# Routing matmuls moved to other PSUM banks and into the first expert's up-projection, and the closing norm and store split into column halves

A Trainium2 kernel in raw Bass, reviewed for correctness before it was run.

## The reference

~~~python
import math
import jax, jax.numpy as jnp
from jax import lax
import numpy as np
D_MODEL = 1024
BATCH = 1
SEQ = 256
DEPTH = 1
ATT_HEADS = 8
HEAD_DIM = 64
ATT_WIDTH = ATT_HEADS * HEAD_DIM
MOBA_BLOCK = 256
MOBA_TOPK = 3
MOBA_QCHUNK = 32
REL_BUCKETS = 32
REL_MAX_DIST = 128
SSM_WIDTH = D_MODEL // 2
SSM_GROUP = 16
SSM_GROUPS = SSM_WIDTH // SSM_GROUP
SSM_STATE = 64
DT_MIN = 1e-3
DT_MAX = 1e-1
N_BRANCH = 2
IN_WIDTH = 3 * ATT_WIDTH + SSM_WIDTH + N_BRANCH * D_MODEL
N_EXPERTS = 32
TOP_K = 4
D_FF = D_MODEL
SWIGLU_ALPHA = 1.702
SWIGLU_LIMIT = 7.0
MOE_BLOCK = 256
RMS_EPS = 1e-6
N_MOD = 6
kernel_name = "hybrid_s5_moba_moe_adaln_block"
def rms_norm(x, g):
    xf = x.astype(jnp.float32)
    y = xf * lax.rsqrt(jnp.mean(xf * xf, axis=-1, keepdims=True) + RMS_EPS)
    return (y * g.astype(jnp.float32)).astype(x.dtype)
def rel_bucket(dist):
    n = jnp.maximum(dist, 0)
    max_exact = REL_BUCKETS // 2
    nf = jnp.maximum(n, 1).astype(jnp.float32)
    large = max_exact + (jnp.log(nf / max_exact) / math.log(REL_MAX_DIST / max_exact)
                         * (REL_BUCKETS - max_exact)).astype(jnp.int32)
    large = jnp.minimum(large, REL_BUCKETS - 1)
    return jnp.where(n < max_exact, n, large)
def s5_ssm(u, a_re, a_im, log_dt, b_re, b_im, c_re, c_im, d_skip):
    bsz, s, _ = u.shape
    f32 = jnp.float32
    uf = u.astype(f32).reshape(bsz, s, SSM_GROUPS, SSM_GROUP)
    lam_re = jnp.minimum(a_re.astype(f32), -1e-4)
    lam_im = a_im.astype(f32)
    dt = jnp.exp(log_dt.astype(f32))[:, None]
    mag = jnp.exp(lam_re * dt)
    lb_re = mag * jnp.cos(lam_im * dt)
    lb_im = mag * jnp.sin(lam_im * dt)
    n_re = lb_re - 1.0
    n_im = lb_im
    den = lam_re * lam_re + lam_im * lam_im
    z_re = ((n_re * lam_re + n_im * lam_im) / den)[..., None]
    z_im = ((n_im * lam_re - n_re * lam_im) / den)[..., None]
    br = b_re.astype(f32)
    bi = b_im.astype(f32)
    bb_re = z_re * br - z_im * bi
    bb_im = z_re * bi + z_im * br
    bu_re = jnp.einsum('bsgc,gpc->bsgp', uf, bb_re)
    bu_im = jnp.einsum('bsgc,gpc->bsgp', uf, bb_im)
    a_re_s = jnp.broadcast_to(lb_re, (1, s, SSM_GROUPS, SSM_STATE))
    a_im_s = jnp.broadcast_to(lb_im, (1, s, SSM_GROUPS, SSM_STATE))
    def combine(e1, e2):
        ar1, ai1, br1, bi1 = e1
        ar2, ai2, br2, bi2 = e2
        return (ar2 * ar1 - ai2 * ai1,
                ar2 * ai1 + ai2 * ar1,
                ar2 * br1 - ai2 * bi1 + br2,
                ar2 * bi1 + ai2 * br1 + bi2)
    _, _, x_re, x_im = lax.associative_scan(combine, (a_re_s, a_im_s, bu_re, bu_im), axis=1)
    y = (jnp.einsum('bsgp,gcp->bsgc', x_re, c_re.astype(f32))
         - jnp.einsum('bsgp,gcp->bsgc', x_im, c_im.astype(f32)))
    y = y.reshape(bsz, s, SSM_WIDTH) + d_skip.astype(f32) * uf.reshape(bsz, s, SSM_WIDTH)
    return y.astype(u.dtype)
def moba_attention(q, k, v, rel_bias):
    bsz, s, h, hd = q.shape
    f32 = jnp.float32
    nb = -(-s // MOBA_BLOCK)
    sp = nb * MOBA_BLOCK
    pad = ((0, 0), (0, sp - s), (0, 0), (0, 0))
    qh = jnp.pad(q, pad).transpose(0, 2, 1, 3) * (hd ** -0.5)
    kb = jnp.pad(k, pad).transpose(0, 2, 1, 3).reshape(bsz, h, nb, MOBA_BLOCK, hd)
    vb = jnp.pad(v, pad).transpose(0, 2, 1, 3).reshape(bsz, h, nb, MOBA_BLOCK, hd)
    k_mean = jnp.mean(kb.astype(f32), axis=3)
    gate = jnp.einsum('bhsd,bhnd->bhsn', qh.astype(f32), k_mean)
    q_blk = jnp.arange(sp) // MOBA_BLOCK
    gate = jnp.where(jnp.arange(nb)[None, :] < q_blk[:, None], gate, -jnp.inf)
    n_sel = min(MOBA_TOPK, nb)
    _, sel = lax.top_k(gate, n_sel)
    n_chunks = sp // MOBA_QCHUNK
    q_c = qh.reshape(bsz, h, n_chunks, MOBA_QCHUNK, hd).transpose(2, 0, 1, 3, 4)
    sel_c = sel.reshape(bsz, h, n_chunks, MOBA_QCHUNK, n_sel).transpose(2, 0, 1, 3, 4)
    b_ix = jnp.arange(bsz)[:, None, None, None]
    h_ix = jnp.arange(h)[None, :, None, None]
    h_ix5 = jnp.arange(h)[None, :, None, None, None]
    offs = jnp.arange(MOBA_BLOCK)
    def chunk(args):
        ci, qc, sc = args
        q_pos = ci * MOBA_QCHUNK + jnp.arange(MOBA_QCHUNK)
        own = (ci * MOBA_QCHUNK) // MOBA_BLOCK
        k_sel = kb[b_ix, h_ix, sc]
        v_sel = vb[b_ix, h_ix, sc]
        s_sel = jnp.einsum('bhqd,bhqnjd->bhqnj', qc, k_sel).astype(f32)
        kpos = sc[..., None] * MOBA_BLOCK + offs
        bias_sel = rel_bias[rel_bucket(q_pos[:, None, None] - kpos), h_ix5]
        s_sel = jnp.where((sc < own)[..., None], s_sel + bias_sel, -jnp.inf)
        k_own = lax.dynamic_index_in_dim(kb, own, axis=2, keepdims=False)
        v_own = lax.dynamic_index_in_dim(vb, own, axis=2, keepdims=False)
        kpos_own = own * MOBA_BLOCK + offs
        bias_own = rel_bias[rel_bucket(q_pos[:, None] - kpos_own[None, :])].transpose(2, 0, 1)
        s_own = jnp.einsum('bhqd,bhjd->bhqj', qc, k_own).astype(f32) + bias_own
        s_own = jnp.where(kpos_own[None, :] <= q_pos[:, None], s_own, -jnp.inf)
        logits = jnp.concatenate(
            [s_sel.reshape(bsz, h, MOBA_QCHUNK, n_sel * MOBA_BLOCK), s_own], axis=-1)
        p = jax.nn.softmax(logits, axis=-1)
        p_sel = p[..., :n_sel * MOBA_BLOCK].reshape(bsz, h, MOBA_QCHUNK, n_sel, MOBA_BLOCK)
        p_own = p[..., n_sel * MOBA_BLOCK:]
        out = (jnp.einsum('bhqnj,bhqnjd->bhqd', p_sel.astype(v_sel.dtype), v_sel)
               + jnp.einsum('bhqj,bhjd->bhqd', p_own.astype(v_own.dtype), v_own))
        return out
    out = lax.map(chunk, (jnp.arange(n_chunks), q_c, sel_c))
    out = out.transpose(1, 0, 3, 2, 4).reshape(bsz, sp, h, hd)
    return out[:, :s]
def hybrid_mixer(h, rel_bias, w_in, a_re, a_im, log_dt, b_re, b_im, c_re, c_im, d_skip,
                 w_glu, w_ssm_out, w_att_out, w_out):
    bsz, s, d = h.shape
    proj = h @ w_in
    q, k, v, u, g_att, g_ssm = jnp.split(
        proj, [ATT_WIDTH, 2 * ATT_WIDTH, 3 * ATT_WIDTH, 3 * ATT_WIDTH + SSM_WIDTH,
               3 * ATT_WIDTH + SSM_WIDTH + D_MODEL], axis=-1)
    heads = (bsz, s, ATT_HEADS, HEAD_DIM)
    att = moba_attention(q.reshape(heads), k.reshape(heads), v.reshape(heads), rel_bias)
    att = att.reshape(bsz, s, ATT_WIDTH) @ w_att_out
    y = jax.nn.gelu(s5_ssm(u, a_re, a_im, log_dt, b_re, b_im, c_re, c_im, d_skip))
    glu_v, glu_g = jnp.split(y @ w_glu, 2, axis=-1)
    ssm = (glu_v * jax.nn.sigmoid(glu_g)) @ w_ssm_out
    merged = jax.nn.sigmoid(g_att) * att + jax.nn.sigmoid(g_ssm) * ssm
    return merged @ w_out
def moe_ffn(h, w_router, b_router, w1, b1, w2, b2):
    bsz, s, d = h.shape
    t = bsz * s
    xt = h.reshape(t, d)
    logits = (xt @ w_router + b_router).astype(jnp.float32)
    top_val, top_idx = lax.top_k(logits, TOP_K)
    gates = jax.nn.softmax(top_val, axis=-1)
    tk = t * TOP_K
    e_flat = top_idx.reshape(tk)
    tok_flat = jnp.arange(tk, dtype=jnp.int32) // TOP_K
    w_flat = gates.reshape(tk)
    order = jnp.argsort(e_flat)
    e_sorted = e_flat[order]
    tok_sorted = tok_flat[order]
    w_sorted = w_flat[order]
    counts = jnp.bincount(e_flat, length=N_EXPERTS)
    starts = jnp.cumsum(counts) - counts
    padded = (counts + MOE_BLOCK - 1) // MOE_BLOCK * MOE_BLOCK
    pad_ends = jnp.cumsum(padded)
    pad_starts = pad_ends - padded
    dest = pad_starts[e_sorted] + (jnp.arange(tk) - starts[e_sorted])
    n_blocks = tk // MOE_BLOCK + N_EXPERTS
    p_rows = n_blocks * MOE_BLOCK
    buf_tok = jnp.zeros((p_rows,), jnp.int32).at[dest].set(tok_sorted)
    buf_w = jnp.zeros((p_rows,), jnp.float32).at[dest].set(w_sorted)
    block_e = jnp.minimum(
        jnp.searchsorted(pad_ends, jnp.arange(n_blocks) * MOE_BLOCK, side='right'), N_EXPERTS - 1)
    xb = xt[buf_tok].reshape(n_blocks, MOE_BLOCK, d)
    def expert_block(args):
        xblk, e = args
        gu = xblk @ w1[e] + b1[e]
        g, up = gu[:, :D_FF], gu[:, D_FF:]
        g = jnp.minimum(g, SWIGLU_LIMIT)
        up = jnp.clip(up, -SWIGLU_LIMIT, SWIGLU_LIMIT)
        act = (up + 1.0) * g * jax.nn.sigmoid(SWIGLU_ALPHA * g)
        return act @ w2[e] + b2[e]
    yb = lax.map(expert_block, (xb, block_e)).reshape(p_rows, d)
    out = jnp.zeros((t, d), yb.dtype).at[buf_tok].add(yb * buf_w[:, None].astype(yb.dtype))
    return out.reshape(bsz, s, d)
def setup_inputs(seed: int = 0) -> dict:
    key = jax.random.key(seed)
    ks = iter(jax.random.split(key, 32))
    f32 = jnp.float32
    L, D, G, P, C = DEPTH, D_MODEL, SSM_GROUPS, SSM_STATE, SSM_GROUP
    def nrm(shape, scale):
        return jax.random.normal(next(ks), shape, f32) * scale
    return {
        "x": nrm((BATCH, SEQ, D), 1.0),
        "c": nrm((BATCH, D), 1.0),
        "rel_bias": nrm((REL_BUCKETS, ATT_HEADS), 0.5),
        "w_ada": nrm((L, D, N_MOD * D), 0.5 * D ** -0.5),
        "b_ada": nrm((L, N_MOD * D), 0.02),
        "g_pre_mix": 1.0 + nrm((L, D), 0.05),
        "g_post_mix": 1.0 + nrm((L, D), 0.05),
        "g_pre_ffn": 1.0 + nrm((L, D), 0.05),
        "g_post_ffn": 1.0 + nrm((L, D), 0.05),
        "w_in": nrm((L, D, IN_WIDTH), D ** -0.5),
        "ssm_a_re": -0.5 + nrm((L, G, P), 0.01),
        "ssm_a_im": math.pi * jnp.arange(P, dtype=f32)[None, None, :] + nrm((L, G, P), 0.01),
        "ssm_log_dt": jax.random.uniform(next(ks), (L, G), f32,
                                         minval=math.log(DT_MIN), maxval=math.log(DT_MAX)),
        "ssm_b_re": nrm((L, G, P, C), (2 * C) ** -0.5),
        "ssm_b_im": nrm((L, G, P, C), (2 * C) ** -0.5),
        "ssm_c_re": nrm((L, G, C, P), (2 * P) ** -0.5 * 4.0),
        "ssm_c_im": nrm((L, G, C, P), (2 * P) ** -0.5 * 4.0),
        "ssm_d": nrm((L, SSM_WIDTH), 1.0),
        "w_glu": nrm((L, SSM_WIDTH, 2 * SSM_WIDTH), SSM_WIDTH ** -0.5),
        "w_ssm_out": nrm((L, SSM_WIDTH, D), SSM_WIDTH ** -0.5),
        "w_att_out": nrm((L, ATT_WIDTH, D), ATT_WIDTH ** -0.5),
        "w_out": nrm((L, D, D), D ** -0.5),
        "w_router": nrm((L, D, N_EXPERTS), D ** -0.5),
        "b_router": nrm((L, N_EXPERTS), 0.01),
        "w_exp_in": nrm((L, N_EXPERTS, D, 2 * D_FF), D ** -0.5),
        "b_exp_in": nrm((L, N_EXPERTS, 2 * D_FF), 0.01),
        "w_exp_out": nrm((L, N_EXPERTS, D_FF, D), D_FF ** -0.5),
        "b_exp_out": nrm((L, N_EXPERTS, D), 0.01),
    }
def reference(x, c, rel_bias, w_ada, b_ada, g_pre_mix, g_post_mix, g_pre_ffn, g_post_ffn,
              w_in, ssm_a_re, ssm_a_im, ssm_log_dt, ssm_b_re, ssm_b_im, ssm_c_re, ssm_c_im,
              ssm_d, w_glu, w_ssm_out, w_att_out, w_out, w_router, b_router,
              w_exp_in, b_exp_in, w_exp_out, b_exp_out):
    cond = jax.nn.silu(c)
    for l in range(DEPTH):
        mod = cond @ w_ada[l] + b_ada[l]
        sh1, sc1, gt1, sh2, sc2, gt2 = [m[:, None, :] for m in jnp.split(mod, N_MOD, axis=-1)]
        h = rms_norm(x, g_pre_mix[l]) * (1.0 + sc1) + sh1
        y = hybrid_mixer(h, rel_bias, w_in[l], ssm_a_re[l], ssm_a_im[l], ssm_log_dt[l],
                         ssm_b_re[l], ssm_b_im[l], ssm_c_re[l], ssm_c_im[l], ssm_d[l],
                         w_glu[l], w_ssm_out[l], w_att_out[l], w_out[l])
        x = x + gt1 * rms_norm(y, g_post_mix[l])
        h = rms_norm(x, g_pre_ffn[l]) * (1.0 + sc2) + sh2
        y = moe_ffn(h, w_router[l], b_router[l], w_exp_in[l], b_exp_in[l],
                    w_exp_out[l], b_exp_out[l])
        x = x + gt2 * rms_norm(y, g_post_ffn[l])
    return x
_drawn_inputs = setup_inputs
def setup_inputs(seed=0):
    import zlib
    import numpy as np
    out = dict(_drawn_inputs(seed))
    spreads = {}
    factors = {'g_post_ffn': 4.236,
     'ssm_a_re': 6.972,
     'b_router': 4.014,
     'b_exp_in': 8.0,
     'b_exp_out': 8.0}
    for name, (base, spread) in spreads.items():
        noise = np.random.default_rng([zlib.crc32(name.encode()), seed]).standard_normal(out[name].shape)
        drawn = base * np.exp(spread * noise) if base else spread * noise
        out[name] = __import__('jax').numpy.asarray(drawn.astype(out[name].dtype))
    for name, factor in factors.items():
        out[name] = (out[name] * factor).astype(out[name].dtype)
    return out
~~~

## The kernel before

This version passed the check below.

Parts that the change does not touch are left out, as marked.

~~~python
from contextlib import ExitStack
import math
import numpy as np
import concourse.bass as bass
from concourse import mybir
F32 = mybir.dt.float32
F32R = mybir.dt.float32r
I32 = mybir.dt.int32
U32 = mybir.dt.uint32
ALU = mybir.AluOpType
ACT = mybir.ActivationFunctionType
AX = mybir.AxisListType.X
P = 128
D = 1024
T = 256
TT = T // P
KD = D // P
HEADS, HD = 8, 64
AW = HEADS * HD
SW = D // 2
KS = SW // P
GROUPS, GC, GP = 32, 16, 64
ST = GROUPS * GP // P
BUCKETS, MAX_DIST = 32, 128
NE, TOPK, FF = 32, 4, 1024
CAP = {"F": 96, "B": P, "H": P // 2, "Q": P // 4}
UNIT = P // 2
LIMIT, ALPHA = 7.0, 1.702
EPS = 1e-6
MASKED = -1.0e30
NOWHERE = 1000.0
GELU_C = math.sqrt(2.0 / math.pi)
ROUND = 12582912.0
C_ID, C_ONE, C_TRI, C_IOTA = 0, P, 2 * P, 3 * P
C_EVEN = 4 * P
C_ODD = C_EVEN + 1
C_KEY = C_ODD + 1
C_KEYC = C_KEY + NE
C_E = C_KEYC + 1
C_RANK = C_E + 1
C_HALF = C_RANK + NE
C_DIAG = C_HALF + P
C_HOT = C_DIAG + NE
N_HOT = 2 * T - 1
C_N = C_HOT + N_HOT
MIX = ["sc1a", "sh1a", "u", "sc1b", "sh1b", "q", "gt1a", "k", "gt1b", "v", "sh2a", "sh2b", "sc2a", "sc2b",
       "ga0", "ga1", "gs0", "gs1", "gt2a", "glu", "gt2b", "ao", "so", "wo0", "wo1"]
ADA = ["sc1a", "sh1a", "sc1b", "sh1b", "gt1a", "gt1b", "sh2a", "sh2b", "sc2a", "sc2b", "gt2a", "gt2b"]
ADA_BANK = [6, 7, 6, 7, 6, 7, 0, 1, 2, 3, 0, 1]
COLUMNS = [n for n, name in enumerate(ADA) if name[:2] in ("sc", "sh")]
FIRST_ROW = ADA.index("gt1a")
ADA_ROW = {n: 2 * ["sh1", "sc1", "gt1", "sh2", "sc2", "gt2"].index(n[:3]) + (n[3] == "b") for n in ADA}
MIX_SLOTS = 4
PW = 4096
GATHERS = ["F", "QQHH", "HHH", "QBQ", "HHH", "QBQ", "HHH", "QBQ", "HHH", "QBQ", "HQQ"]
KIND = "".join(GATHERS)
FIRST_OF = [sum(map(len, GATHERS[:g])) for g in range(len(GATHERS) + 1)]
GROUP_OF = [g for g, kinds in enumerate(GATHERS) for _ in kinds]
assert len(KIND) == NE and KIND[0] == "F"
WIDTH = [sum(CAP[k] for k in kinds) for kinds in GATHERS]
COLUMN = [sum(CAP[KIND[q]] for q in range(FIRST_OF[GROUP_OF[p]], FIRST_OF[GROUP_OF[p] + 1])
              if "FBHQ".index(KIND[q]) < "FBHQ".index(KIND[p]) or (KIND[q] == KIND[p] and q < p)) for p in range(NE)]
XE_W = max(WIDTH)
BY_SIZE = [p for kind in "FBHQ" for p in range(NE) if KIND[p] == kind]
N_BIG, N_HALF = KIND.count("B"), KIND.count("H")
SLOTS = 15
SLOT_W = 2048
SLOT_AT = [8, 9, 10, 11, 2, 3, 4, 5, 6, 7, 0, 1, 12, 13, 14]
# ... lines 69 to 71 left out
ROUNDS = parts(0)
FIRST_ROUNDS = len(ROUNDS)
ROUNDS_AT = {p: [] for p in range(NE)}
# ... lines 75 to 80 left out
THROUGH = [sum(r[0] <= g for r in ROUNDS) for g in range(len(GATHERS))]
PICKS = [p + (p > 0) for p in range(NE + 1)]
CHUNK = [sum(2 if q in "FB" else 1 for q in KIND[:p]) for p in range(NE + 1)]
LOADS = [(0, "in", k) for k in range(8)] + [(0, "out", k) for k in range(4)] + [(1, "in", k) for k in range(8)]
# ... lines 85 to 87 left out
LOAD = {what: n for n, what in enumerate(LOADS)}
USED = [n for n, load in enumerate(LOADS) if load[0] == 0 and load[1] == "in"]
# ... lines 90 to 92 left out
SLOT_OF = list(range(SLOTS))
for n in range(SLOTS, len(LOADS)):
    SLOT_OF.append(SLOT_OF[USED[n - SLOTS]])
NTH = [SLOT_OF[:n + 1].count(SLOT_OF[n]) for n in range(len(LOADS))]
PASSES = -(-(T - CAP["Q"]) // UNIT)
FILLS = []
# ... lines 99 to 106 left out
FILL = {(name, b): f for f, (name, b, _) in enumerate(FILLS)}
# ... lines 108 to 147 left out
def build(nc, x, c, rel_bias, w_ada, b_ada, g_pre_mix, g_post_mix, g_pre_ffn, g_post_ffn, w_in,
# ... lines 149 to 152 left out
    with ctx:
        def sb(name, shape, dt=F32):
            return ctx.enter_context(nc.sbuf_tensor(name, shape, dt))
        def sem(name):
            return ctx.enter_context(nc.semaphore(name))
# ... lines 158 to 167 left out
        with ExitStack() as mixer:
            ring = mixer.enter_context(nc.sbuf_tensor("ring", [P, MIX_SLOTS + 2, PW], F32))
            work = mixer.enter_context(nc.sbuf_tensor("work", [P, 19712], F32))
# ... lines 171 to 184 left out
        psum = ctx.enter_context(nc.psum_tensor("psum", [P, 8, 512], F32))
# ... lines 186 to 221 left out
        BT = btct[:, 0:1024].rearrange("p (r j s) -> p r j s", r=2, j=4)
        CT = btct[:, 1024:2048].rearrange("p (r j s) -> p r j s", r=2, j=4)
# ... lines 224 to 420 left out
        def _(sp):
            def source(name):
# ... lines 423 to 435 left out
                return w_in[0][:, col:col + 512], 8
            sp.dma_start(cst[:, :], const[:, 0:C_HOT]).then_inc(const_in, 16)
            for a in range(TT):
                sp.dma_start(xs[:, a, :], x[0, a * P:(a + 1) * P, :]).then_inc(x_in, 16)
            for n, name in enumerate(MIX):
                s = n % MIX_SLOTS
                if name == "q":
                    sp.dma_start(hot, const[0:BUCKETS + 1, C_HOT:C_HOT + N_HOT]).then_inc(b_rows_in, 16)
                    for r, b in enumerate((ssm_b_re, ssm_b_im)):
                        sp.dma_start(b_in[:, r, :, :], b[0].rearrange("(s a) p c -> (a p) s c", a=2)).then_inc(param_in, 16)
                    for r, cc in enumerate((ssm_c_re, ssm_c_im)):
                        sp.dma_start(c_in[:, r, :, :], cc[0].rearrange("(j g) c p -> (g c) j p", j=4)).then_inc(param_in, 16)
                if name == "sh2a":
                    sp.wait_ge(bias_out, 16)
                    sp.dma_start(bias_rows[:, :, 0:N_HOT],
                                 bias_line.rearrange("h (o n) -> h o n", o=1).broadcast_to([HEADS, P, N_HOT])
                                 ).then_inc(bias_out, 16)
                if n >= MIX_SLOTS:
                    before = MIX[n - MIX_SLOTS]
                    if before in ADA:
                        sp.wait_ge(ada_part, ADA.index(before) + 1)
                    else:
                        sp.wait_ge(fill_done, used_up(n - MIX_SLOTS))
                src, k = source(name)
                sp.dma_start(slot(s, k), src.rearrange("(k p) n -> p k n", p=P)).then_inc(slot_in[s], 16)
            def load(n, e):
                _, which, k = LOADS[n]
                if n >= SLOTS:
                    sp.wait_ge(*freed(USED[n - SLOTS]))
                sp.dma_start(slot_w(SLOT_OF[n]), moe_source(e, which, k)).then_inc(w_in_sem[SLOT_OF[n]], 16)
            sp.wait_ge(x_ready, 8)
            first = slice(0, 1)
            for n in range(4):
                load(n, first)
            for name, s in (("ao", 1), ("so", 2), ("wo0", 3), ("wo1", 0)):
                assert MIX.index(name) % MIX_SLOTS == s
                sp.wait_ge(fill_done, used_up(MIX.index(name)))
                n = SLOT_AT.index(2 * s)
                load(n, first)
                load(n + 1, first)
            sp.wait_ge(order_ready, 1)
            sp.wait_ge(x1_ready, 2 * TT)
            expert_at = {}
            for n in range(12, len(LOADS)):
                p = LOADS[n][0]
                if p and p not in expert_at:
                    expert_at[p] = bass.ds(sp.value_load(order[0:1, p:p + 1], min_val=0, max_val=NE - 1), 1)
                load(n, expert_at[p])
            sp.wait_ge(route_ready, 1)
            more = sp.value_load(flag[0:1, 0:1], min_val=0, max_val=1)
            with sp.If(more > 0):
                with sp.Fori(0, PASSES * NE) as f:
                    sp.wait_ge(x_done, f + 1)
                    e = bass.ds(sp.value_load(order[0:1, bass.ds(f, 1)], min_val=0, max_val=NE - 1), 1)
                    for s in range(12):
                        which, k = ("in", s) if s < 8 else ("out", s - 8)
                        sp.dma_start(slot_w(s), moe_source(e, which, k)).then_inc(w_in_sem[s], 16)
            for a in range(TT):
                sp.wait_ge(out_ready, a + 1)
                sp.dma_start(out[0, a * P:(a + 1) * P, :], xs[:, a, :]).then_inc(stored, 16)
            sp.wait_ge(stored, 16 * TT)
        @block.gpsimd
        def _(pool):
            G = Steps(pool, g_step)
            gtt = pool.tensor_tensor
            def gchain(ins):
                G.do(ins)
                G.settle()
            gchain(pool.memset(relb, MASKED))
            pool.dma_start(relb[0:BUCKETS, :], rel_bias).then_inc(relb_ready, 16)
            gchain(pool.memset(nhalf, -0.5))
            def root(n, bias):
                gchain(pool.tensor_scalar(ms[:, n:n + 1], ss[:, n:n + 1], 1.0 / D, bias, ALU.mult, ALU.add))
                gtt(rstd[:, n:n + 1], ms[:, n:n + 1], nhalf[:, 0:1], ALU.pow).then_inc(rstd_ready, 1)
            for n in range(TT):
                pool.wait_ge(squares, n + 1)
                root(n, EPS)
            G.do(pool.memset(tab_c[:, :, 0:1], 1.0))
# ... lines 514 to 538 left out
            for n in range(8):
# ... lines 540 to 551 left out
                gchain(gtt(t3, zr3, tsn, ALU.mult))
                gtt(xi3, xi3, t3, ALU.add).then_inc(x_ready, 1)
                pool.wait_ge(x_ready, n + 1)
            pool.dma_start(row_g2, broadcast(g_post_ffn, 0, D)).then_inc(g_post_in, 16)
            pool.wait_ge(y_done, 8)
            for h in range(2):
# ... lines 558 to 572 left out
            for a in range(TT):
                pool.dma_start(xs[:, a, :], x[0, a * P:(a + 1) * P, :]).then_inc(x_again, 16)
            for h in range(2):
                low = slice((2 * h + 1) * NE, (2 * h + 2) * NE)
                gtt(b1_hl[low, :], b1_raw[low, :], b1_hl[low, :].bitcast(F32), ALU.subtract).then_inc(b1_ready, 1)
            pool.wait_ge(b1_ready, 2)
            for n in range(TT):
                pool.wait_ge(squares, TT + 2 * n + 1)
                gchain(pool.tensor_scalar(ss[:, n:n + 1], ss_y[:, 2 * n:2 * n + 1], 1.0 / D, 4.0 * EPS, ALU.mult, ALU.add))
                pool.wait_ge(squares, TT + 2 * n + 2)
                gchain(pool.tensor_scalar(ms[:, n:n + 1], ss_y[:, 2 * n + 1:2 * n + 2], 1.0 / D, ss[:, n:n + 1], ALU.mult, ALU.add))
                gtt(rstd[:, n:n + 1], ms[:, n:n + 1], nhalf[:, 0:1], ALU.pow).then_inc(rstd_ready, 1)
                pool.wait_ge(x1_squares, n + 1)
                root(n, EPS)
            for n in range(TT):
                pool.wait_ge(squares, 3 * TT + n + 1)
                root(n, EPS)
        @block.tensor
        def _(pe):
            def arrive(name):
                n = MIX.index(name)
                pe.wait_ge(slot_in[n % MIX_SLOTS], 16 * (n // MIX_SLOTS + 1))
                return n % MIX_SLOTS
            def free_bank(f):
                if f >= 2:
                    who, count = emptied(f - 2)
                    pe.wait_ge(emptied_sem[who], count)
                return bank[4 + f % 2]
            pe.wait_ge(const_in, 16)
            pe.wait_ge(vec_in, 160)
            pe.wait_ge(vrow_ready, 1)
            pe.transpose(bank[3][:, 0:108], vrow[0:108, :], ident[0:108, 0:108]).then_inc(vrow_turned, 1)
            def ada_parts(n):
                before = [m for m in range(n) if ADA_BANK[m] == ADA_BANK[n]]
# ... lines 607 to 811 left out
            for k in range(KD):
                pe.matmul(bank[6][:, 0:NE], shift_b[:, k, :], wr[:, k, :], start=k == 0, stop=False)
            pe.matmul(bank[6][:, 0:NE], ones[0:1, :], br[:, :], start=False, stop=True).then_inc(base_done, 1)
            pe.wait_ge(glu_ready, 1)
            arrive("so")
# ... lines 817 to 860 left out
                for j in range(k_n):
                    k = k0 + j
                    for a in range(TT):
                        mm = pe.matmul(out_b[:, j * w:(j + 1) * w], h2[:, a, k * P:(k + 1) * P], pick[:, g % 2, a, 0:w],
                                       start=a == 0, stop=a == TT - 1)
                mm.then_inc(gathered, 1)
            pe.wait_ge(moe_in, 80)
            for n in range(FIRST_ROUNDS):
                gather(n, bank[4 + n])
                if n == 0:
                    pe.wait_ge(rg_ready, 1)
                    for a in range(TT):
                        mm = pe.transpose(bank[2][0:2 * NE, a * P:(a + 1) * P], rg[:, a, :], ident)
                    mm.then_inc(rg_turned, 1)
            pe.wait_ge(pos_ready, 1)
            pe.matmul(bank[1][0:1, 2 * NE:3 * NE], cst[0:NE, C_E:C_E + 1], pos[0:NE, :], start=True, stop=True
                      ).then_inc(order_done, 1)
            pe.wait_ge(rgT_ready, 1)
            pe.wait_ge(order_ready, 1)
            for a in range(TT):
                pe.matmul(bank[0][:, a * NE:(a + 1) * NE], rgT[0:NE, a * P:(a + 1) * P], pos[0:NE, :],
                          start=True, stop=True)
            for a in range(TT):
                mm = pe.matmul(bank[1][:, a * NE:(a + 1) * NE], rgT[NE:2 * NE, a * P:(a + 1) * P], pos[NE:2 * NE, :],
                               start=True, stop=True)
            mm.then_inc(order_done, 1)
            pe.wait_ge(over_ready, 1)
            pe.matmul(bank[6][0:1, 0:2], over, ones[:, 0:2], start=True, stop=True).then_inc(over_done, 1)
            def begin_sums():
                pe.wait_ge(xe_in, THROUGH[1])
                for a in range(TT):
                    for n in range(4):
                        mm = pe.matmul(acc(a, n), rgT[NE:2 * NE, a * P:(a + 1) * P], b2all[:, 256 * n:256 * n + 256],
                                       start=a == 0, stop=False, skip_group_check=True)
                mm.then_inc(acc_ready, 1)
                pe.wait_ge(acc_ready, 1)
            left = [None]
            def shared_bank(copied, count):
                if left[0]:
                    pe.wait_ge(*left[0])
# ... lines 901 to 934 left out
                for b in range(2):
                    if KIND[p] == "Q":
                        for i in range(2):
                            mm = pe.matmul(bank[0][:, 256 * b:256 * b + 256], sel[:, p % 2, i * P:(i + 1) * P],
                                           b1_hl[:, 512 * b + 256 * i:512 * b + 256 * i + 256], start=False, stop=i == 1,
                                           skip_group_check=True)
                    else:
                        half = slice(64 * h, 64 * h + 64) if is_big(p) else slice(0, P)
                        mm = pe.matmul(bank[b], sel[half, p % 2, 0:P], b1_hl[half, 512 * b:512 * b + 512],
                                       start=False, stop=True, skip_group_check=True)
                mm.then_inc(up_done, 1)
            def up_first():
                pe.wait_ge(order_ready, 2)
                pe.wait_ge(pos_ready, 1)
                for k in range(8):
                    pe.wait_ge(xe_in, 1 + k // ROUNDS[0][2])
                    w, free = arrived(0, "in", k)
                    for b in range(2):
                        for n in range(2):
                            pe.matmul(bank[b][64 * n:64 * n + 64, :], xe[:, 0, k, 0:64],
                                      w[:, FF * b + 512 * n:FF * b + 512 * n + 512], start=k == 0, stop=False,
                                      tile_position=(0, 64 * n), skip_group_check=True)
                    for b in range(2):
                        for n in range(4):
                            mm = pe.matmul(bank[2][32 * n:32 * n + 32, 256 * b:256 * b + 256], xe[:, 0, k, 64:96],
                                           w[:, FF * b + 256 * n:FF * b + 256 * n + 256], start=k == 0 and b == 0, stop=False,
                                           tile_position=(0, 32 * n), skip_group_check=True)
                    mm.then_inc(free, 1)
# ... lines 963 to 1046 left out
                            col = 0 if kind == "Q" else 256 * (m % 2)
                            y = y_out[rows, (c + (m // 2 if kind == "B" else 0)) % 4, col:col + 256]
                            if kind == "B":
                                mm = pe.matmul(acc(a, m), turned, y, start=False, stop=p == NE - 1, skip_group_check=True)
                            else:
                                mm = pe.matmul(acc(a, m), turned[rows], y, start=False,
                                               stop=p == NE - 1, tile_position=(rows.start, 0), skip_group_check=True)
                if p == NE - 1:
                    mm.then_inc(acc_ready, 1)
            gathers = iter(range(FIRST_ROUNDS, len(ROUNDS)))
            pe.wait_ge(b1_ready, 2)
            up_first()
            for r in range(len(ROUNDS_AT[0])):
                gather(next(gathers), bank[4 + r])
            turn_pick(0, 0)
            up(1, 0)
            pe.wait_ge(xe_in, FIRST_ROUNDS + 2)
            turn_act(0, 0)
            turn_act(0, 1)
            turn_pick(0, 1)
            up(2, 0)
            pe.wait_ge(pickT_ready, 2)
            pe.wait_ge(aT_ready, 2)
            for s in range(4):
                down_first(s)
# ... lines 1072 to 1146 left out
        def _(act):
# ... lines 1148 to 1173 left out
            for n in range(TT):
                act.activation(junk, xs[:, n, :], ACT.Square, accum_out=ss[:, n:n + 1]).then_inc(squares, 1)
                act.wait_ge(squares, n + 1)
            for half in range(2):
                copy_ada(2 * half)
# ... lines 1179 to 1184 left out
            act.wait_ge(bline_done, 1)
            act.activation(bline, bank[6][0:HEADS, 0:N_HOT], ACT.Copy).then_inc(bline_ready, 1)
            act.wait_ge(bline_ready, 1)
            act.dma_start(bias_line, bline).then_inc(bias_out, 16)
            def empty(name, b, dst, func=ACT.Copy, scale=1.0):
                f = FILL[(name, b)]
                act.wait_ge(fill_done, f + 1)
# ... lines 1192 to 1209 left out
            def pair_out(j):
                act.wait_ge(pv_done, 2 * j + 2)
                act.activation(attT[:, j, :], bank[3][:, 0:T], ACT.Copy).then_inc(att_ready, 1)
            for h in range(HEADS):
                act.wait_ge(max_ready, h + 1)
                lo = lg_m[h % 2]
                act.activation(lo[:, 0:P], lo[:, 0:P], ACT.Exp, bias=mx[:, 0:1], accum_out=sums[:, 0:1]).then_inc(exp_done, 1)
                act.activation(lo[:, P:3 * P], lo[:, P:3 * P], ACT.Exp, bias=mx[:, 1:2], accum_out=sums[:, 1:2]).then_inc(exp_done, 1)
                name = ("ga0", "ga1", "gs0", "gs1")[h // 2]
                empty(name, h % 2, two(ga_t, h) if h < 4 else two(gs_t, h - 4), ACT.Tanh, 0.5)
                if h % 2 == 0 and h:
                    pair_out(h // 2 - 1)
                act.wait_ge(p_turned, h + 1)
                act.activation(pt_m[h % 2], bank[6 + h % 2][:, 0:3 * P], ACT.Copy).then_inc(pT_ready, 1)
            copy_ada(10)
            pair_out(HEADS // 2 - 1)
# ... lines 1226 to 1237 left out
            act.wait_ge(moe_in, 64)
            act.activation(b1_hl[:, :], b1_raw[:, :], ACT.Copy).then_inc(b1_hi_ready, 1)
            def square_y(a, n):
                f = FILL[(f"wo{n}", a)]
                act.wait_ge(fill_done, f + 1)
                act.activation(junk[:, 512 * n:512 * n + 512], bank[4 + f % 2], ACT.Square,
                               accum_out=ss_y[:, 2 * a + n:2 * a + n + 1]).then_inc(squares, 1)
            def square_x1(a):
                act.wait_ge(x1_ready, 2 * a + 2)
                act.activation(junk, xs[:, a, :], ACT.Square, accum_out=ss[:, a:a + 1]).then_inc(x1_squares, 1)
            def normal_x1(a):
                act.wait_ge(rstd_ready, TT + 2 * a + 2)
                act.activation(h2[:, a, :], xs[:, a, :], ACT.Copy, scale=rstd[:, a:a + 1]).then_inc(normed, 1)
            square_y(0, 0)
            square_y(0, 1)
            act.wait_ge(squares, TT + 2)
            square_x1(0)
            act.wait_ge(x1_squares, 1)
            square_y(1, 0)
            for n in range(2):
                act.wait_ge(h_turned, TT + n + 1)
                act.activation(rT[:, 4 * n:4 * n + 4, 0:P], bank[6 + n].rearrange("p (k t) -> p k t", k=4),
                               ACT.Copy).then_inc(rT_ready, 1)
            normal_x1(0)
            act.wait_ge(top_ready, 1)
            act.activation(topx[:, 0, 0:TOPK], top[:, 0, 0:TOPK], ACT.Exp, bias=ms2[:, 0:1],
                           accum_out=sums[:, 0:1]).then_inc(topexp, 1)
            act.wait_ge(squares, TT + 3)
            square_y(1, 1)
            act.wait_ge(squares, TT + 4)
            square_x1(1)
            normal_x1(1)
            act.wait_ge(top_ready, 2)
            act.activation(topx[:, 1, 0:TOPK], top[:, 1, 0:TOPK], ACT.Exp, bias=ms2[:, 1:2],
                           accum_out=sums[:, 1:2]).then_inc(topexp, 1)
            act.wait_ge(rg_turned, 1)
            act.activation(rgT, bank[2][0:2 * NE, 0:T], ACT.Copy).then_inc(rgT_ready, 1)
            def rows_in(n, in_b):
                act.wait_ge(gathered, n + 1)
                g, k0, k_n = ROUNDS[n]
                for k in range(k0, k0 + k_n):
                    last = act.activation(xe[:, g % 2, k, 0:WIDTH[g]], in_b[:, (k - k0) * WIDTH[g]:(k - k0 + 1) * WIDTH[g]],
                                          ACT.Identity, bias=x_shift[:, k:k + 1], scale=x_scale[:, k:k + 1])
                last.then_inc(xe_in, 1)
            def gate_tanh(p, h):
                act.wait_ge(g_ready, CHUNK[p] + h + 1)
                w = act_width(p, h)
                act.activation(th_c[:, 0:w], g_c[:, 0:w], ACT.Tanh, scale=ALPHA / 2).then_inc(gate_th, 1)
            def act_in(p, h):
# ... lines 1287 to 1292 left out
            def pick_in(p, h=0):
                act.wait_ge(pick_turned, PICKS[p] + h + 1)
                act.activation(pickT_of(p, h), bank[3][:, 0:T], ACT.Copy).then_inc(pickT_ready, 1)
            def y_in(p):
                act.wait_ge(y_ready, p + 1)
# ... lines 1298 to 1331 left out
            with act.If(more > 0):
                with act.Fori(0, PASSES * NE) as f:
                    act.wait_ge(x_gathered, f + 1)
                    for k in range(KD):
                        act.activation(xe[:, 0, k, 0:64], bank[3][:, 64 * k:64 * k + 64], ACT.Identity,
                                       bias=x_shift[:, k:k + 1], scale=x_scale[:, k:k + 1])
                    act.activation(pickT[:, 0, :], bank[2][:, 0:T], ACT.Copy).then_inc(x_in_place, 1)
                    act.wait_ge(x_g, f + 1)
                    act.activation(th_c, g_c, ACT.Tanh, scale=ALPHA / 2).then_inc(x_th, 1)
                    act.wait_ge(x_turned, f + 1)
                    act.activation(aT[:, 0, :, :].rearrange("p q s -> p (q s)"), bank[3], ACT.Copy).then_inc(x_aT, 1)
                    act.wait_ge(x_y, f + 1)
                    act.activation(y_out[:, 0, :], bank[2], ACT.Copy).then_inc(x_copied, 1)
            act.wait_ge(normed, 3 * TT)
            for n in range(TT):
                act.activation(act_t.rearrange("p c (b n) -> p (c b) n", b=2), psum[:, 4:8, 256 * n:256 * n + 256],
                               ACT.Square, accum_out=ss[:, n:n + 1]).then_inc(squares, 1)
                act.wait_ge(squares, 3 * TT + n + 1)
        @block.vector
        def _(dve):
            V = Steps(dve, v_step)
            tt, ts, stt = dve.tensor_tensor, dve.tensor_scalar, dve.scalar_tensor_tensor
            def chain(ins):
                V.do(ins)
                V.settle()
            dve.memset(b_rows, 0.0).then_inc(b_rows_clear, 1)
            dve.wait_ge(vec_in, 160)
            dve.tensor_copy(vrow[0:ST, :].rearrange("s (a p) -> s a p", a=2),
                            ldt_in.rearrange("s (a o) -> s a o", o=1).broadcast_to([ST, 2, GP])).then_inc(vrow_ready, 1)
            dve.wait_ge(vrow_turned, 1)
            dve.tensor_copy(vcol, bank[3][:, 0:108]).then_inc(vcol_ready, 1)
# ... lines 1363 to 1367 left out
            dve.tensor_copy(cond_b, cond_c.rearrange("p (k o) -> p k o", o=1).broadcast_to([P, KD, 32]))
            ts(firsts, ones, cst[:, C_E:C_E + 1], None, ALU.is_gt).then_inc(cond_ready, 1)
            V.do(ts(lam, are, -1e-4, None, ALU.min))
            chain(tt(theta, aim, ldt, ALU.mult))
# ... lines 1372 to 1385 left out
            for a in range(TT):
                dve.wait_ge(rstd_ready, a + 1)
                ts(xs[:, a, :], xs[:, a, :], rstd[:, a:a + 1], None, ALU.mult).then_inc(normed, 1)
            chain(tt(m1, rho, ec, ALU.mult))
            chain(tt(m2, rho, es, ALU.mult))
# ... lines 1391 to 1532 left out
            dve.wait_ge(gelu_th, 1)
            stt(yv, gt_, 1.0, yv, ALU.add, ALU.mult).then_inc(gelu_out, 1)
            dve.wait_ge(act_emptied, emptied(FILL[("ao", 3)])[1])
            chain(stt(ao_flat, ta_flat, 1.0, ao_flat, ALU.add, ALU.mult))
            empty_ada(11)
            dve.wait_ge(act_emptied, emptied(FILL[("glu", 3)])[1])
            stt(gv, gt_, 1.0, gv, ALU.add, ALU.mult).then_inc(glu_ready, 1)
            for b in range(4):
                f = FILL[("so", b)]
                v = slice(512 * b, 512 * b + 512)
                dve.wait_ge(fill_done, f + 1)
                stt(gs_flat[:, v], gs_flat[:, v], 1.0, bank[4 + f % 2][:, :], ALU.add, ALU.mult).then_inc(dve_emptied, 1)
                dve.wait_ge(dve_emptied, emptied(f)[1])
                stt(ao_flat[:, v], gs_flat[:, v], 0.25, ao_flat[:, v], ALU.mult, ALU.add).then_inc(merged_ready, 1)
            dve.wait_ge(base_done, 1)
            V.do(dve.tensor_copy(base, bank[6][:, 0:NE]))
# ... lines 1549 to 1552 left out
            def weighed_y(a, n):
                f = FILL[(f"wo{n}", a)]
                dve.wait_ge(squares, TT + 2 * a + n + 1)
                tt(y_sb[:, a, 512 * n:512 * n + 512], bank[4 + f % 2], row_g[:, 512 * n:512 * n + 512], ALU.mult
                   ).then_inc(dve_emptied, 1)
            def new_x(a):
                dve.wait_ge(x_again, 16 * TT)
                dve.wait_ge(rstd_ready, TT + 2 * a + 1)
                dve.wait_ge(dve_emptied, emptied(FILL[("wo1", a)])[1])
                for n in range(2):
                    v = slice(512 * n, 512 * n + 512)
                    stt(xs[:, a, v], y_sb[:, a, v], rstd[:, a:a + 1], xs[:, a, v], ALU.mult, ALU.add).then_inc(x1_ready, 1)
            def by_choice(v):
                return v[:, :, 0:TOPK].rearrange("p a (j o) -> p a j o", o=1).broadcast_to([P, TT, TOPK, NE])
            def largest(a):
                dve.wait_ge(logit_done, a + 1)
                dve.wait_ge(rstd_ready, TT + 2 * a + 2)
                chain(stt(lgr[:, a, :], bank[a][:, 0:NE], rstd[:, a:a + 1], base, ALU.mult, ALU.add))
                chain(dve.max(top[:, a, :], lgr[:, a, :]))
# ... lines 1572 to 1613 left out
            chain(ts(key_cmp, key_row, key_col, None, ALU.is_gt))
            chain(dve.tensor_reduce(rank, key_cmp, AX, ALU.add))
            ts(pos, cst[:, C_RANK:C_RANK + NE], rank, None, ALU.is_equal).then_inc(pos_ready, 1)
            chain(tt(key_col, key_col, cst[:, C_KEYC:C_KEYC + 1], ALU.subtract))
            V.do(ts(key_cmp[:, 1:2], rank, 0.5, -64.0 * (CAP["B"] - CAP["F"]), ALU.is_lt, ALU.mult))
            V.do(ts(over, rank, N_BIG + 0.5, -64.0 * (CAP["B"] - CAP["H"]), ALU.is_gt, ALU.mult))
            chain(ts(key_cmp[:, 0:1], rank, N_BIG + N_HALF + 0.5, -64.0 * (CAP["H"] - CAP["Q"]), ALU.is_gt, ALU.mult))
            chain(ts(over, over, key_cmp[:, 0:1], key_cmp[:, 1:2], ALU.add, ALU.add))
            chain(ts(over, over, 64.0 * CAP["B"], None, ALU.add))
            tt(over, key_col, over, ALU.is_gt).then_inc(over_ready, 1)
            dve.wait_ge(order_done, 1)
            dve.tensor_copy(order[:, :].rearrange("o (r e) -> o r e", r=PASSES),
                            bank[1][0:1, 2 * NE:3 * NE].rearrange("o (r e) -> o r e", r=1).broadcast_to([1, PASSES, NE])
                            ).then_inc(order_ready, 1)
            dve.wait_ge(order_done, 2)
            V.do(dve.tensor_copy(rowp.rearrange("p a e -> p (a e)"), bank[0][:, 0:2 * NE]))
            V.do(ts(gatp.rearrange("p a e -> p (a e)"), bank[1][:, 0:2 * NE], 0.5, None, ALU.mult))
            V.settle()
            dve.sem_inc(order_ready, 1)
            def spread(v, n):
                return v.rearrange("p (o s) -> p o s", o=1).broadcast_to([P, n, v.shape[1]])
            def pick_rows(g):
                if g >= 2:
                    dve.wait_ge(gathered, THROUGH[g - 2])
                for kind in "BHQ":
                    places = [p for p in range(FIRST_OF[g], FIRST_OF[g + 1]) if KIND[p] == kind]
                    if not places:
                        continue
                    n, cap, col = len(places), CAP[kind], COLUMN[places[0]]
# ... lines 1643 to 1668 left out
            def chunk(p, h):
# ... lines 1670 to 1683 left out
                if c >= 2:
                    dve.wait_ge(act_turned, c - 1)
                stt(act_t[:, c % 2, 0:w], th, 1.0, u, ALU.add, ALU.mult).then_inc(act_ready, 1)
            dve.wait_ge(over_done, 1)
            chain(ts(m1[0:1, 0:1], bank[6][0:1, 0:1], 0.5, None, ALU.is_gt))
            dve.tensor_copy(flag[0:1, 0:1], m1[0:1, 0:1]).then_inc(route_ready, 1)
# ... lines 1690 to 1708 left out
            with dve.If(more > 0):
# ... lines 1710 to 1719 left out
                with dve.Fori(0, PASSES * NE) as f:
                    dve.wait_ge(x_done, f + 1)
                    for a in range(TT):
                        row = rowx[:, a, bass.ds(f, 1)]
                        ts(pick[:, 0, a, 0:UNIT], iota[:, 0:UNIT], row, None, ALU.is_equal)
                        ts(pick_g[:, a, :].rearrange("p (o s) -> p o s", o=2), spread(iota[:, 0:UNIT], 2), row,
                           gatx[:, a, bass.ds(f, 1)], ALU.is_equal, ALU.mult)
                    ts(sel[:, 0, 0:P], cst[:, C_HALF:C_HALF + P], posx[:, bass.ds(f, 1)], None, ALU.mult).then_inc(x_pick, 1)
                    dve.wait_ge(x_up, f + 1)
                    ts(g_c, bank[0], LIMIT, None, ALU.min).then_inc(x_g, 1)
                    ts(u_c, bank[1], LIMIT, -LIMIT, ALU.min, ALU.max).then_inc(x_u, 1)
                    dve.wait_ge(x_u, 2 * f + 1)
                    stt(u_c, u_c, 1.0, g_c, ALU.add, ALU.mult).then_inc(x_u, 1)
                    dve.wait_ge(x_u, 2 * f + 2)
                    dve.wait_ge(x_th, f + 1)
                    stt(act_t[:, 0, :], th_c, 1.0, u_c, ALU.add, ALU.mult).then_inc(x_act, 1)
                dve.wait_ge(x_done, PASSES * NE + 1)
            dve.wait_ge(acc_ready, 2)
            dve.drain()
            dve.sem_inc(normed, TT)
            dve.wait_ge(squares, 4 * TT)
            for a in range(TT):
                dve.wait_ge(rstd_ready, 3 * TT + a + 1)
                stt(y_fin[:, a, :].rearrange("p (b n) -> p b n", b=4), psum[:, 4:8, 256 * a:256 * a + 256], rstd[:, a:a + 1],
                    row_g2.rearrange("p (b n) -> p b n", b=4), ALU.mult, ALU.mult).then_inc(scaled, 1)
                dve.wait_ge(scaled, 1 + a)
                tt(xs[:, a, :], xs[:, a, :], y_fin[:, a, :], ALU.add).then_inc(out_ready, 1)
_INS = ["x", "c", "rel_bias", "w_ada", "b_ada", "g_pre_mix", "g_post_mix", "g_pre_ffn", "g_post_ffn", "w_in",
        "ssm_a_re", "ssm_a_im", "ssm_log_dt", "ssm_b_re", "ssm_b_im", "ssm_c_re", "ssm_c_im", "ssm_d", "w_glu",
        "w_ssm_out", "w_att_out", "w_out", "w_router", "b_router", "w_exp_in", "b_exp_in", "w_exp_out", "b_exp_out"]
def kernel(**inputs):
    import concourse.bacc as _bacc
    from concourse.bass_utils import run_bass_kernel_spmd as _run
    nc = _bacc.Bacc("TRN2", target_bir_lowering=False, num_devices=1)
    arrays, args = {}, []
    for name in _INS:
        a = np.ascontiguousarray(inputs[name])
        arrays[f"in_{name}"] = a
        args.append(nc.dram_tensor(f"in_{name}", a.shape, mybir.dt.from_np(a.dtype), kind="ExternalInput").ap())
    arrays["in_const"] = constants()
    args.append(nc.dram_tensor("in_const", (P, C_N), F32, kind="ExternalInput").ap())
    args.append(nc.dram_tensor("bias_line", (HEADS, N_HOT), F32, kind="Internal").ap())
    args.append(nc.dram_tensor("bias_rows", (HEADS, P, 512), F32, kind="Internal").ap())
    args.append(nc.dram_tensor("out_0", (1, T, D), F32, kind="ExternalOutput").ap())
# ... lines 1764 to 1767 left out
~~~

## The change

The first expert's up-projection needs PSUM banks 0, 1 and 2. The routing transposes and place matmuls therefore move to banks 3, 6 and 7, and `by_place()` runs after the first K slice, so PE can start on the expert weights before routing has finished. At the end, ACT squares one pair of accumulator banks while DVE multiplies the other pair by `row_g2`, and then they swap. GpSimd adds the two half sums into one `rstd`, a fused multiply-add finishes each 512-column half, and each half is stored as soon as it is ready.

~~~diff
--- before.py
+++ after.py
@@ -490,11 +490,13 @@
                     for s in range(12):
                         which, k = ("in", s) if s < 8 else ("out", s - 8)
                         sp.dma_start(slot_w(s), moe_source(e, which, k)).then_inc(w_in_sem[s], 16)
             for a in range(TT):
-                sp.wait_ge(out_ready, a + 1)
-                sp.dma_start(out[0, a * P:(a + 1) * P, :], xs[:, a, :]).then_inc(stored, 16)
-            sp.wait_ge(stored, 16 * TT)
+                for n in range(2):
+                    v = slice(512 * n, 512 * n + 512)
+                    sp.wait_ge(out_ready, 2 * a + n + 1)
+                    sp.dma_start(out[0, a * P:(a + 1) * P, v], xs[:, a, v]).then_inc(stored, 16)
+            sp.wait_ge(stored, 64)
         @block.gpsimd
         def _(pool):
             G = Steps(pool, g_step)
             gtt = pool.tensor_tensor
@@ -585,9 +587,13 @@
                 pool.wait_ge(x1_squares, n + 1)
                 root(n, EPS)
             for n in range(TT):
                 pool.wait_ge(squares, 3 * TT + n + 1)
-                root(n, EPS)
+                gchain(pool.tensor_scalar(ss[:, n:n + 1], ss_y[:, n:n + 1], 1.0 / D, EPS, ALU.mult, ALU.add))
+            for n in range(TT):
+                pool.wait_ge(squares, 4 * TT + n + 1)
+                gchain(pool.tensor_scalar(ms[:, n:n + 1], ss_y[:, TT + n:TT + n + 1], 1.0 / D, ss[:, n:n + 1], ALU.mult, ALU.add))
+                gtt(rstd[:, n:n + 1], ms[:, n:n + 1], nhalf[:, 0:1], ALU.pow).then_inc(rstd_ready, 1)
         @block.tensor
         def _(pe):
             def arrive(name):
                 n = MIX.index(name)
@@ -869,24 +875,25 @@
                 gather(n, bank[4 + n])
                 if n == 0:
                     pe.wait_ge(rg_ready, 1)
                     for a in range(TT):
-                        mm = pe.transpose(bank[2][0:2 * NE, a * P:(a + 1) * P], rg[:, a, :], ident)
+                        mm = pe.transpose(bank[6][0:2 * NE, a * P:(a + 1) * P], rg[:, a, :], ident)
                     mm.then_inc(rg_turned, 1)
             pe.wait_ge(pos_ready, 1)
-            pe.matmul(bank[1][0:1, 2 * NE:3 * NE], cst[0:NE, C_E:C_E + 1], pos[0:NE, :], start=True, stop=True
+            pe.matmul(bank[7][0:1, 2 * NE:3 * NE], cst[0:NE, C_E:C_E + 1], pos[0:NE, :], start=True, stop=True
                       ).then_inc(order_done, 1)
-            pe.wait_ge(rgT_ready, 1)
-            pe.wait_ge(order_ready, 1)
-            for a in range(TT):
-                pe.matmul(bank[0][:, a * NE:(a + 1) * NE], rgT[0:NE, a * P:(a + 1) * P], pos[0:NE, :],
-                          start=True, stop=True)
-            for a in range(TT):
-                mm = pe.matmul(bank[1][:, a * NE:(a + 1) * NE], rgT[NE:2 * NE, a * P:(a + 1) * P], pos[NE:2 * NE, :],
-                               start=True, stop=True)
-            mm.then_inc(order_done, 1)
-            pe.wait_ge(over_ready, 1)
-            pe.matmul(bank[6][0:1, 0:2], over, ones[:, 0:2], start=True, stop=True).then_inc(over_done, 1)
+            def by_place():
+                pe.wait_ge(rgT_ready, 1)
+                pe.wait_ge(order_ready, 1)
+                for a in range(TT):
+                    pe.matmul(bank[3][:, a * NE:(a + 1) * NE], rgT[0:NE, a * P:(a + 1) * P], pos[0:NE, :],
+                              start=True, stop=True)
+                for a in range(TT):
+                    mm = pe.matmul(bank[7][:, a * NE:(a + 1) * NE], rgT[NE:2 * NE, a * P:(a + 1) * P], pos[NE:2 * NE, :],
+                                   start=True, stop=True)
+                mm.then_inc(order_done, 1)
+                pe.wait_ge(over_ready, 1)
+                pe.matmul(bank[6][0:1, 0:2], over, ones[:, 0:2], start=True, stop=True).then_inc(over_done, 1)
             def begin_sums():
                 pe.wait_ge(xe_in, THROUGH[1])
                 for a in range(TT):
                     for n in range(4):
@@ -943,11 +950,11 @@
                         mm = pe.matmul(bank[b], sel[half, p % 2, 0:P], b1_hl[half, 512 * b:512 * b + 512],
                                        start=False, stop=True, skip_group_check=True)
                 mm.then_inc(up_done, 1)
             def up_first():
-                pe.wait_ge(order_ready, 2)
-                pe.wait_ge(pos_ready, 1)
                 for k in range(8):
+                    if k == 1:
+                        by_place()
                     pe.wait_ge(xe_in, 1 + k // ROUNDS[0][2])
                     w, free = arrived(0, "in", k)
                     for b in range(2):
                         for n in range(2):
@@ -1055,8 +1062,9 @@
                     mm.then_inc(acc_ready, 1)
             gathers = iter(range(FIRST_ROUNDS, len(ROUNDS)))
             pe.wait_ge(b1_ready, 2)
             up_first()
+            pe.wait_ge(order_ready, 2)
             for r in range(len(ROUNDS_AT[0])):
                 gather(next(gathers), bank[4 + r])
             turn_pick(0, 0)
             up(1, 0)
@@ -1270,9 +1278,9 @@
             act.wait_ge(top_ready, 2)
             act.activation(topx[:, 1, 0:TOPK], top[:, 1, 0:TOPK], ACT.Exp, bias=ms2[:, 1:2],
                            accum_out=sums[:, 1:2]).then_inc(topexp, 1)
             act.wait_ge(rg_turned, 1)
-            act.activation(rgT, bank[2][0:2 * NE, 0:T], ACT.Copy).then_inc(rgT_ready, 1)
+            act.activation(rgT, bank[6][0:2 * NE, 0:T], ACT.Copy).then_inc(rgT_ready, 1)
             def rows_in(n, in_b):
                 act.wait_ge(gathered, n + 1)
                 g, k0, k_n = ROUNDS[n]
                 for k in range(k0, k0 + k_n):
@@ -1342,12 +1350,16 @@
                     act.activation(aT[:, 0, :, :].rearrange("p q s -> p (q s)"), bank[3], ACT.Copy).then_inc(x_aT, 1)
                     act.wait_ge(x_y, f + 1)
                     act.activation(y_out[:, 0, :], bank[2], ACT.Copy).then_inc(x_copied, 1)
             act.wait_ge(normed, 3 * TT)
-            for n in range(TT):
-                act.activation(act_t.rearrange("p c (b n) -> p (c b) n", b=2), psum[:, 4:8, 256 * n:256 * n + 256],
-                               ACT.Square, accum_out=ss[:, n:n + 1]).then_inc(squares, 1)
-                act.wait_ge(squares, 3 * TT + n + 1)
+            for h in range(2):
+                if h:
+                    act.wait_ge(scaled, TT)
+                for n in range(TT):
+                    act.activation(act_t[:, n, :].rearrange("p (b n) -> p b n", b=2),
+                                   psum[:, 4 + 2 * h:6 + 2 * h, 256 * n:256 * n + 256], ACT.Square,
+                                   accum_out=ss_y[:, TT * h + n:TT * h + n + 1]).then_inc(squares, 1)
+                act.wait_ge(squares, 3 * TT + TT * (h + 1))
         @block.vector
         def _(dve):
             V = Steps(dve, v_step)
             tt, ts, stt = dve.tensor_tensor, dve.tensor_scalar, dve.scalar_tensor_tensor
@@ -1622,13 +1634,13 @@
             chain(ts(over, over, 64.0 * CAP["B"], None, ALU.add))
             tt(over, key_col, over, ALU.is_gt).then_inc(over_ready, 1)
             dve.wait_ge(order_done, 1)
             dve.tensor_copy(order[:, :].rearrange("o (r e) -> o r e", r=PASSES),
-                            bank[1][0:1, 2 * NE:3 * NE].rearrange("o (r e) -> o r e", r=1).broadcast_to([1, PASSES, NE])
+                            bank[7][0:1, 2 * NE:3 * NE].rearrange("o (r e) -> o r e", r=1).broadcast_to([1, PASSES, NE])
                             ).then_inc(order_ready, 1)
             dve.wait_ge(order_done, 2)
-            V.do(dve.tensor_copy(rowp.rearrange("p a e -> p (a e)"), bank[0][:, 0:2 * NE]))
-            V.do(ts(gatp.rearrange("p a e -> p (a e)"), bank[1][:, 0:2 * NE], 0.5, None, ALU.mult))
+            V.do(dve.tensor_copy(rowp.rearrange("p a e -> p (a e)"), bank[3][:, 0:2 * NE]))
+            V.do(ts(gatp.rearrange("p a e -> p (a e)"), bank[7][:, 0:2 * NE], 0.5, None, ALU.mult))
             V.settle()
             dve.sem_inc(order_ready, 1)
             def spread(v, n):
                 return v.rearrange("p (o s) -> p o s", o=1).broadcast_to([P, n, v.shape[1]])
@@ -1736,15 +1748,21 @@
                 dve.wait_ge(x_done, PASSES * NE + 1)
             dve.wait_ge(acc_ready, 2)
             dve.drain()
             dve.sem_inc(normed, TT)
-            dve.wait_ge(squares, 4 * TT)
+            for h in (1, 0):
+                if h == 0:
+                    dve.wait_ge(squares, 4 * TT)
+                for a in range(TT):
+                    v = slice(512 * h, 512 * h + 512)
+                    tt(y_fin[:, a, v].rearrange("p (b n) -> p b n", b=2), psum[:, 4 + 2 * h:6 + 2 * h, 256 * a:256 * a + 256],
+                       row_g2[:, v].rearrange("p (b n) -> p b n", b=2), ALU.mult).then_inc(scaled, 1)
+            dve.wait_ge(scaled, 2 * TT)
             for a in range(TT):
                 dve.wait_ge(rstd_ready, 3 * TT + a + 1)
-                stt(y_fin[:, a, :].rearrange("p (b n) -> p b n", b=4), psum[:, 4:8, 256 * a:256 * a + 256], rstd[:, a:a + 1],
-                    row_g2.rearrange("p (b n) -> p b n", b=4), ALU.mult, ALU.mult).then_inc(scaled, 1)
-                dve.wait_ge(scaled, 1 + a)
-                tt(xs[:, a, :], xs[:, a, :], y_fin[:, a, :], ALU.add).then_inc(out_ready, 1)
+                for n in range(2):
+                    v = slice(512 * n, 512 * n + 512)
+                    stt(xs[:, a, v], y_fin[:, a, v], rstd[:, a:a + 1], xs[:, a, v], ALU.mult, ALU.add).then_inc(out_ready, 1)
 _INS = ["x", "c", "rel_bias", "w_ada", "b_ada", "g_pre_mix", "g_post_mix", "g_pre_ffn", "g_post_ffn", "w_in",
         "ssm_a_re", "ssm_a_im", "ssm_log_dt", "ssm_b_re", "ssm_b_im", "ssm_c_re", "ssm_c_im", "ssm_d", "w_glu",
         "w_ssm_out", "w_att_out", "w_out", "w_router", "b_router", "w_exp_in", "b_exp_in", "w_exp_out", "b_exp_out"]
 def kernel(**inputs):
~~~

## The check

The check is the build for the chip, then a run in the instruction-level simulator with its race detector on. The run must end, and the outputs must be finite and agree with the reference within bounds. The ways it can end:

A. it passes
B. a data race: two accesses to the same memory (SBUF, PSUM or DRAM) that nothing orders, a PSUM bank conflict among them
C. a semaphore race: a wait that different increments can meet, or an increment or clear that is not ordered with a wait and can change what the wait sees
D. deadlock or hang: instructions wait on each other for ever, whether the build finds the cycle, the simulator stops, or the run times out
E. NaN or inf turns up in an output or on the way
F. wrong values: finite, but they differ from the reference by more than the check allows
G. a read of memory that was never written or still holds another tile's data, or an access out of bounds
H. the build refuses the kernel: no space, an operand or instruction that the hardware rules do not allow, or a check of the builder such as low-precision accumulation
I. the chip stops the program with an error

## The review, before the run

**Banks 0, 1, 2 (up_first, k = 0).** The old `order_ready` 2 wait protected place results that now live elsewhere. What remains is the logits, which DVE reads in `largest` before `rg_ready`, and other DVE reads before `pos_ready`. PE has waited on both semaphores before `up_first`. Bank 2 was already free at `rg_ready`, because the old transpose wrote it there.

**Bank 6.** The `rg` transpose writes it after `rg_ready`. ACT's `rT` copies from it come before the logits. ACT reads it into `rgT`, and `over` overwrites it only after `pe.wait_ge(rgT_ready, 1)`. DVE's read of `over` and the later gathers keep their former order on both engines. The hidden routing lines on DVE are the open point: a PSUM count in bank 6 read after `rg_ready` would now collide.

**Bank 7.** The order matmul follows `pos_ready`. DVE copies row 0, columns 64 to 95, and raises `order_ready` to 1. `by_place` waits for that before writing columns 0 to 63. The group 1 gathers may reach bank 7, and `pe.wait_ge(order_ready, 2)` now stands before them.

**Bank 3.** It is written after `rgT_ready` and `order_ready`, which cover all earlier ACT and DVE reads. `turn_pick` reuses it after `order_ready` 2, which follows `V.settle()`.

**Open accumulation.** `by_place` writes only banks 3, 6 and 7, so its `start=True` cannot clear the bits of the open groups in banks 0 to 2. The Trainium skill's PSUM page limits that clearing to the written bank and quadrants.

**Gather banks.** The old unguarded `over` in bank 6 already implied that the first rounds stay in banks 4 and 5.

**Deadlock.** At k = 0 PE needs `xe_in` 1, after gather 0 and `rg_turned`, both issued earlier. Inside `by_place` it needs `rgT_ready`, `order_ready` 1 and `over_ready`. DVE reaches the last two with only `order_done` 1, issued before `up_first`; ACT reaches `rgT_ready` with `rg_turned`. No cycle.

**Closing banks.** ACT squares banks 4 and 5 while DVE multiplies banks 6 and 7. ACT waits `scaled` 2 before 6 and 7. DVE waits `squares` 8 before 4 and 5. The pairs never meet, and DVE's first half waits on nothing from ACT.

**Counts.**
- `squares` stands at 6 before the end: ACT raises it to 7 and 8, then 9 and 10. GpSimd waits for 7, 8, 9, 10.
- `scaled` reaches 4, and DVE waits 4 before reading `y_fin`.
- `rstd_ready` stands at 6, then 7 and 8, matching `3 * TT + a + 1`.
- `out_ready` runs 1 to 4 against `2 * a + n + 1`.
- `stored` is 4 × 16 = 64.

**Scratch.** `act_t[:, n, :]` is 512 wide and separate per `n`. The second half reuses it after ACT waits for `squares` 8. `ss_y` has the four columns `square_y` used. GpSimd's earlier reads of them precede `rstd_ready` 6, which ACT awaited in `normal_x1(1)`. `accum_out` overwrites, as the repeated use of `ss` shows.

**y_fin.** DVE now writes it while ACT writes `act_t`; before, the two were ordered. The declaration is hidden, and an alias with `act_t` would race. A 2048-float view of a weight slot, `h2` or `y_out` would be safe, since PE has finished by `acc_ready` 2 or, where the `more > 0` branch runs, by DVE's wait for `x_done` `PASSES * NE + 1`.

**Numerics and shapes.** `ss_y[h=0]/D + EPS`, plus `ss_y[h=1]/D`, then the power −0.5, is the same mean square. Columns `512h` match banks `4+2h` and `5+2h`, with operands `[P, 2, 256]`. Each multiply has one PSUM input. The in-place `stt` on `xs` has the same form as `new_x`.

The least trusted place is bank 6 at `rg_ready`, followed by the storage of `y_fin`.

A 83%, B 9%, C 1%, D 2%, E 1%, F 2%, G 1%, H 1%, I 0%.

Forecast: A.

## The result

The version passed the check. It also gave the right result on a Trainium2 chip.

## Which parts matter

Each of these was run through the same check:

- the change without its part at lines 1346 to 1349 (from `for n in range(TT):`) of the kernel before: failed with a data race ("PsumBankConflict: PSUM bank conflict (core 0): DVE READ(psum) and the earlier Activation READ(psum) both use PSUM bank 6, partitions 0-31, and nothing orders them: the earlier instruction is Activation instruction #340 and engine DVE is only synchronized with Activation instructions through #339. Two engines may not access one 2048-byte PSUM bank within the same 32-partition quadrant at the same time, reads included and whether or not their bytes overlap (here partitions 0-127 on Activation and 0-127 on DVE): the bank is one single-ported RAM per partiti")
- the change without its part at lines 1626 to 1746 (from `bank[1][0:1, 2 * NE:3 * NE].rearrange("o (r e) -> o r e", r=1).broadca`) of the kernel before: failed with a data race ("PsumBankConflict: PSUM bank conflict (core 0): DVE READ(psum) and the earlier PE WRITE(psum) both use PSUM bank 1, partitions 0-31, and nothing orders them: the earlier instruction is PE instruction #738 and engine DVE is only synchronized with PE instructions through #735. Two engines may not access one 2048-byte PSUM bank within the same 32-partition quadrant at the same time, reads included and whether or not their bytes overlap (here partitions 0-63 on PE and 0-0 on DVE): the bank is one single-ported RAM per partition and the hardware does not arbit")

## Why

**Banks 1 and 7 around the order matmul.** PE now starts `up_first` without waiting for `order_ready`, so banks 0, 1 and 2 take accumulators while routing is unfinished. This is safe only because every routing result still to be read sits elsewhere: bank 3, 6 or 7.

The run without the DVE part shows it. DVE then still copied `order` from bank 1, and the detector reported that read (partitions 0-0) against a PE write on partitions 0-63. The k = 0 trip writes bank 0 with n = 0 and 1, then bank 1 with n = 0, which covers partitions 0 to 63. The report fits that third matmul. Besides the conflict, the copy would have read a bank that the order matmul no longer writes. That omitted part also spans the closing DVE code, and the report says nothing about it.

**Inside `by_place`.** `pe.wait_ge(rgT_ready, 1)` lets ACT finish reading `rgT` from bank 6 before the `over` matmul writes there. `pe.wait_ge(order_ready, 1)` lets DVE finish reading bank 7 before the place matmuls write it. `pe.wait_ge(order_ready, 2)` now stands after `up_first()`, before the group 1 gathers and before `turn_pick(0, 0)` can reuse bank 3. Dropping that wait would leave DVE's reads of banks 3 and 7 to whatever waits `up_first`, `gather` and `turn_pick` hold in left-out lines (not run).

**Open sums.** Banks 0 to 2 hold open groups when `by_place` issues `start=True`. By the PSUM page of the Trainium skill, such a matmul clears the accumulate bits of its own bank and quadrants only. Left in banks 0 and 1, the place matmuls would have wiped the k = 0 sums (not run).

**No cycle.** On PE the order matmul comes first, then k = 0, then `by_place`. On DVE `over_ready` is raised before `dve.wait_ge(order_done, 1)`, and the order copy that raises `order_ready` to 1 follows. PE has therefore issued what DVE needs before PE waits on DVE in `by_place`. The `rg` transposes that ACT needs are issued earlier still.

**Closing banks.** `for h in (1, 0)` sends DVE to banks 6 and 7 while ACT squares 4 and 5. ACT waits for `scaled` 2 before 6 and 7, and DVE waits for `squares` 8 before 4 and 5. With the old four-bank ACT loop kept, the run failed: ACT and DVE both read bank 6 with nothing ordering them. Two reads were enough. The order (0, 1) on DVE would also meet ACT in banks 6 and 7, since `scaled` 2 would then mark the wrong pair (not run).

**Counts and numerics.**
- `squares` goes from 6 to 10, and GpSimd waits for 7, 8, 9 and 10.
- `scaled` ends at 4, `rstd_ready` at 8 and `out_ready` at 4.
- `stored` ends at 64, which is four stores of 16.
- `rstd` comes from `ss_y[:, n]/D + EPS` plus `ss_y[:, TT + n]/D`, the same mean square in two halves. The product with `row_g2` now precedes the one with `rstd`, a rounding difference only.

**Not settled.** The storage behind `y_fin`, the number of gather rounds and the waits inside `gather` are in left-out lines. The passing run covers them, but shows only that they hold, not which line does it. No run isolates `by_place`, the moved `order_ready` wait or the GpSimd sums.

## On a chip

The PSUM page of the Trainium skill says that the chip neither stalls nor arbitrates two engines on one bank and quadrant, and raises an error instead, mostly with wrong data, so the bank handoffs had to hold there too; this version did give the right result on a Trainium2 chip. How much time the earlier start or the split store saves is shown by nothing here.

## The review in hindsight

The forecast of A was right. Two steps decided it. The first was that what remained in banks 0 to 2 had been consumed before `rg_ready` and `pos_ready`, while all later routing results had moved. The second was "The pairs never meet", reached from the two cross waits with their values. Both runs with a part left out failed in these two areas, so the review looked in the right places.

It named bank 6 at `rg_ready` and the storage of `y_fin` as the weakest points, and both held. The banks of the first gathers were inferred from the old unguarded `over` write. Printed code supports that further: `1 + k // ROUNDS[0][2]` with a group width of 96 fits up to five K slices to a 512-column bank, hence two rounds, in banks 4 and 5, if the left-out `parts` fills its banks.

## What to carry to other kernels

When a PSUM result moves to another bank so that later work can start earlier, move its writer and every reader together, and then find the wait that protects the bank's next user. Two engines that start on opposite halves of one result's banks and then swap need a cross wait in each direction, with counts that name the right half; reads against reads collide too. A wait that is removed must be checked for every buffer it protected, and placed again before the first of those that is still at risk.
